# A change to a kernel

A Trainium2 kernel in Tile for eight cores. Each change is traced through the code before it is run; then its result is given, and at the end why.

## The inputs

From the reference program:

~~~python
D_MODEL = 1024
BATCH = 1
SEQ = 512
DEPTH = 1
HEAD_DIM = 64
A_HEADS = 8
A_KV_HEADS = 2
B_HEADS = 8
B_KV_HEADS = 2
WINDOW = 128
BLOCK = 128
GRID_W = 64
ROPE_THETA = 10000.0
N_EXPERTS = 32
TOP_K = 4
D_FF = 1024
MOE_BLOCK = 128
SWIGLU_LIMIT = 7.0
SWIGLU_ALPHA = 1.702
LN_EPS = 1e-5
RMS_EPS = 1e-6
NEG_INF = -1e30
DN_ALPHA = (2.0 * DEPTH) ** 0.25
DN_BETA = (8.0 * DEPTH) ** -0.25
A_Q = A_HEADS * HEAD_DIM
A_KV = A_KV_HEADS * HEAD_DIM
B_Q = B_HEADS * HEAD_DIM
B_KV = B_KV_HEADS * HEAD_DIM
IN_SPLITS = (A_Q, A_KV, A_KV, B_Q, B_KV, B_KV, D_MODEL, D_MODEL)
IN_WIDTH = sum(IN_SPLITS)
IN_OFFSETS = tuple(int(o) for o in np.cumsum(IN_SPLITS)[:-1])
ALIBI_SLOPES = tuple(2.0 ** (-8.0 * (h + 1) / A_HEADS) for h in range(A_HEADS))
kernel_name = "hybrid_window_grid_attn_moe_deepnorm"
~~~

The reference program's inputs, by name, type and shape, before any split over the cores:

~~~text
x: bfloat16 [1, 512, 1024]
ln0_g: bfloat16 [1024]
ln0_b: bfloat16 [1024]
w_in: bfloat16 [1, 1024, 3584]
a_sink: bfloat16 [1, 8]
b_q_norm: bfloat16 [1, 64]
b_k_norm: bfloat16 [1, 64]
w_branch_a: bfloat16 [1, 512, 1024]
w_branch_b: bfloat16 [1, 512, 1024]
w_out: bfloat16 [1, 1024, 1024]
ln1_g: bfloat16 [1, 1024]
ln1_b: bfloat16 [1, 1024]
w_router: bfloat16 [1, 1024, 32]
b_router: bfloat16 [1, 32]
w_gate: bfloat16 [1, 32, 1024, 1024]
b_gate: bfloat16 [1, 32, 1024]
w_up: bfloat16 [1, 32, 1024, 1024]
b_up: bfloat16 [1, 32, 1024]
w_down: bfloat16 [1, 32, 1024, 1024]
b_down: bfloat16 [1, 32, 1024]
ln2_g: bfloat16 [1, 1024]
ln2_b: bfloat16 [1, 1024]
~~~

## The kernel

This version passes the check below. Parts that the changes do not touch are left out, as marked.

~~~python
import numpy as np
import concourse.bass as bass
from concourse import mybir
F32 = mybir.dt.float32
BF = mybir.dt.bfloat16
ALU = mybir.AluOpType
ACTF = mybir.ActivationFunctionType
AX = mybir.AxisListType
CORES = ("core_a", "core_b", "hbm")
GROUP = [list(range(8))]
ALPHA = 2.0 ** 0.25
NEG = -1e30
CAP = 128
def input_shard_spec():
    e = (None, CORES, None, None)
    b = (None, CORES, None)
    return {"w_gate": e, "w_up": e, "w_down": e, "b_gate": b, "b_up": b}
def _tables():
    tok = np.arange(512)
    row, col = tok // 64, tok % 64
    inv = 10000.0 ** (-np.arange(16, dtype=np.float64) * (2.0 / 32))
    ang_r = (row[:, None] * inv[None, :]).reshape(4, 128, 16).transpose(1, 0, 2).reshape(128, 64)
# ... lines 23 to 27 left out
    ident = np.eye(128)
# ... lines 29 to 31 left out
    iota = np.tile(p[None, :], (128, 1)).astype(np.float64)
# ... lines 33 to 40 left out
    bias = np.stack([np.where(dist <= 128, -(2.0 ** -(h + 1)) * dist, NEG) for h in range(8)], 1)
    bias = bias.astype(np.float32).reshape(128, 8 * 384)
    return f32, bf, bias
def build(tc, ins, outs, dbg=None):
# ... lines 45 to 55 left out
    cst = es.enter_context(tc.tile_pool(name="cst", bufs=1))
    wpool = es.enter_context(tc.tile_pool(name="wp", bufs=13))
    es_p = ExitStack()
    ps = [es_p.enter_context(tc.tile_pool(name="psA", bufs=1, space=bass.MemoryType.PSUM))]
    nbufs = {"bank": 5, "sm": 2, "o": 1}
    def bank(shape, dt=F32, name="bank", tag="bank"):
        return ps[0].tile(shape, dt, name=name, tag=tag, bufs=nbufs[tag])
    def small(shape, dt=F32, name="small"):
        return bank(shape, dt, name, "sm")
    def unit(name):
        return [wpool.tile([128, 4, 1024], BF, name=f"{name}{i}", tag="unit") for i in range(2)]
    def dump(nm, ap):
        if dbg is not None and nm in dbg:
            nc.sync.dma_start(out=dbg[nm], in_=ap)
# ... lines 70 to 73 left out
    pa1 = es_1.enter_context(tc.tile_pool(name="pa1", bufs=1))
    pa = es_a.enter_context(tc.tile_pool(name="pa", bufs=1))
    xt = pa1.tile([128, 4, 1024], BF, name="xt")
    wi = pa1.tile([128, 8, 640], BF, name="wi")
    x_nat = x.rearrange("(t p) d -> p t d", p=128)
    def wslice(dst0, off, n):
        nc.sync.dma_start(out=wi[:, :, dst0:dst0 + n], in_=w_in[:, :, bass.ds(off, n)])
    tf = cst.tile([128, f32t.shape[1]], F32, name="tf")
    tb = cst.tile([128, bft.shape[1]], BF, name="tb")
    gbr = pa1.tile([16, 128], BF, name="gbr")
    gbr1 = pa1.tile([16, 128], BF, name="gbr1")
    grow = pa1.tile([1, 192], BF, name="grow")
# ... lines 86 to 98 left out
    wslice(384, 1536 + pid * 256, 256)
    nc.gpsimd.dma_start(out=grow[:, 0:64], in_=ins["b_q_norm"][0:1, :])
    nc.gpsimd.dma_start(out=grow[:, 64:128], in_=ins["b_k_norm"][0:1, :])
    nc.sync.dma_start(out=tf[:, 0:160], in_=f32_d[:, 0:160])
    nc.sync.dma_start(out=grow[:, 128:129], in_=ins["a_sink"][0:1, bass.ds(pid, 1)])
    biasA = cst.tile([128, 384], BF, name="biasA")
    nc.sync.dma_start(out=biasA[:], in_=bias_d[:, bass.ds(pid * 384, 384)])
    xo = cst.tile([128, 512], BF, name="xo")
    wr = cst.tile([128, 8, 32], BF, name="wr")
    brow = cst.tile([1, 32], BF, name="brow")
    bdn = cst.tile([32, 1024], BF, name="bdn")
    bgr = cst.tile([64, 128], BF, name="bgr")
    vrow = cst.tile([8, 512], BF, name="vrow")
    vb = [cst.tile([128, 512], BF, name=nm_) for nm_ in ("g0b", "b0b", "g1b", "b1b", "g2b", "b2b")]
    g0b, b0b, g1b, b1b, g2b, b2b = vb
    smalls = [(gbr1[0:8, :], ins["ln1_g"].rearrange("o (k p) -> (o k) p", p=128)),
              (gbr1[8:16, :], ins["ln1_b"].rearrange("o (k p) -> (o k) p", p=128)),
              (wr[:], ins["w_router"][0].rearrange("(k p) e -> p k e", p=128)),
              (tf[:, 160:416], f32_d[:, 160:416])]
    for h in range(2):
        smalls.append((xo[h * 64:(h + 1) * 64, :], x[bass.ds(pid * 64, 64), h * 512:(h + 1) * 512]))
    for n_ in range(2):
        for h in range(2):
            smalls.append((vb[n_][h * 64:(h + 1) * 64, :], vecs[n_][:, h * 512:(h + 1) * 512].broadcast_to([64, 512])))
    smalls.append((brow[:], ins["b_router"][:, :]))
    for n_ in range(4):
        smalls.append((vrow[2 * n_:2 * n_ + 2, :], vecs[n_ + 2].rearrange("o (h f) -> (o h) f", h=2)))
    smalls.append((tb[:, 384:896], bf_d[:, 384:896]))
    for i, nm in enumerate(("b_gate", "b_up")):
        smalls.append((bgr[i * 32:(i + 1) * 32, :], ins[nm][0].rearrange("e (f p) -> (e f) p", p=128)))
    smalls.append((bdn[:], ins["b_down"][0]))
    chain = []
    def stream(dst, src):
        d = nc.sync.dma_start(out=dst, in_=src)
        n_ = len(chain)
        depth = 8 if n_ < 18 else 3 if 27 <= n_ < 32 or 40 <= n_ < 46 else 4 if n_ < 76 else 6
        if len(chain) >= depth:
            tc.add_manual_dep(d.ins, chain[-depth].ins.name,
                              mybir.DependencyInfo(mybir.DependencyClass.Sync, mybir.DependencyReason.DATA),
                              reason="bounded backlog")
        chain.append(d)
        for _ in range(min(len(smalls), 1 + len(chain) % 2)):
            dst_, src_ = smalls.pop(0)
            nc.sync.dma_start(out=dst_, in_=src_)
    def stream_mat(dst, m):
        v = m.rearrange("(k p) n -> p k n", p=128)
        for k in range(8):
            stream(dst[k // 4][:, k % 4, :], v[:, k, :])
    wb = unit("wb")
    for h, nm in ((0, "w_branch_a"), (1, "w_branch_b")):
# ... lines 149 to 153 left out
    ident, selr, ones, tri, iota = [tb[:, i * 128:(i + 1) * 128] for i in range(5)]
# ... lines 155 to 158 left out
    mhalf = cst.tile([128, 8], F32, name="mhalf")
    nc.vector.memset(mhalf[:], -0.5)
    def rsqrt(o, v, n):
        nc.gpsimd.tensor_tensor(out=o, in0=v, in1=mhalf[:, 0:n], op=ALU.pow)
    xT = pa.tile([128, 8, 512], BF, name="xT")
    st6 = pa1.tile([128, 4, 2, 6], F32, name="st6")
    mv = pa1.tile([128, 4, 2], F32, name="mv")
    gcf = cst.tile([128, 4, 8], F32, name="gcf")
    gb4 = cst.tile([128, 8, 4], BF, name="gb4")
    nat = pa.tile([128, 4, 6, 64], BF, name="nat")
    kA = pa.tile([128, 512], BF, name="kA")
    nc.gpsimd.memset(nat[:, :, 5, :], 0.0)
    nc.gpsimd.memset(kA[64:128, :], 0.0)
    warm = cst.tile([1, 8], F32, name="warm")
# ... lines 173 to 178 left out
        nc.scalar.copy(out=xT[:, :, t * 128:(t + 1) * 128], in_=tp[:])
# ... lines 180 to 188 left out
    gqk = cst.tile([128, 2, 64], F32, name="gqk")
    nc.scalar.copy(out=gqk[:].rearrange("p a d -> p (a d)"), in_=gqs[:])
    for t in range(4):
        nc.vector.bn_aggr(out=mv[:, t, :], in_=st6[:, t, :, :])
    rstd = pa.tile([128, 4], F32, name="rstd")
    vep = pa1.tile([128, 4], F32, name="vep")
    sv = pa1.tile([128, 4, 3], F32, name="sv")
    nc.vector.tensor_scalar(out=vep[:], in0=mv[:, :, 1], scalar1=1e-5, scalar2=None, op0=ALU.add)
    nc.vector.tensor_scalar(out=sv[:, :, 0], in0=mv[:, :, 0], scalar1=-1.0, scalar2=None, op0=ALU.mult)
    wp_ = pa.tile([128, 8, 640], BF, name="wpr")
    wl = pa.tile([128, 8, 128], BF, name="wl")
# ... lines 200 to 204 left out
    st6r = pa1.tile([128, 4, 3, 2], BF, name="st6r")
# ... lines 206 to 209 left out
    shi = pa.tile([4, 640], BF, name="shi")
    slo = pa.tile([4, 640], BF, name="slo")
    def fold_act(c0, c1):
        for k in range(8):
            nc.scalar.activation(wp_[:, k, c0:c1], wi[:, k, c0:c1], ACTF.Copy, scale=gcf[:, 0, k:k + 1])
    def colsum(c0, c1):
        sA = small([4, 512], name="sA")
        n = c1 - c0
        for k in range(8):
            nc.tensor.matmul(sA[:, 0:n], lhsT=gb4[:, k, :], rhs=wi[:, k, c0:c1], start=(k == 0), stop=(k == 7))
        nc.scalar.copy(out=shi[:, c0:c1], in_=sA[:, 0:n])
        nc.vector.tensor_sub(out=slo[:, c0:c1], in0=sA[:, 0:n], in1=shi[:, c0:c1])
# ... lines 222 to 230 left out
    rows = pa.tile([6, 512], BF, name="rows")
    nc.scalar.copy(out=rows[:], in_=rp[:])
# ... lines 233 to 238 left out
    cosG = pa.tile([128, 4, 2, 64], F32, name="cosG")
    sinG = pa.tile([128, 4, 2, 64], F32, name="sinG")
    gsw = pa1.tile([128, 2, 64], F32, name="gsw")
# ... lines 242 to 245 left out
    for i in range(2):
        for tg, gsrc, dst in ((trig[0], gqk, cosG), (trig[1], gsw, sinG)):
            for b in range(2):
# ... lines 249 to 253 left out
                nc.gpsimd.tensor_mul(out=dst[:, :, i, b * 32:(b + 1) * 32].rearrange("p t (s j) -> p t s j", s=2), in0=tv, in1=gb_)
    def spread(i, dst):
        bp = bank([128, 512], name="bp")
        for h in range(2):
            nc.tensor.matmul(bp[h * 64:(h + 1) * 64, :], lhsT=ident[0:8, 2 * i + h:2 * i + h + 1].broadcast_to([8, 64]), rhs=vrow[:], start=True, stop=True)
        nc.scalar.copy(out=dst[:], in_=bp[:])
# ... lines 260 to 262 left out
    wrf = cst.tile([128, 8, 2, 32], F32, name="wrf")
    onesf = cst.tile([128, 128], F32, name="onesf")
    nc.gpsimd.memset(onesf[:], 1.0)
    epsr = cst.tile([1, 2, 2], F32, name="epsr")
# ... lines 267 to 271 left out
    pa2 = es_a.enter_context(tc.tile_pool(name="pa2", bufs=1, reuse_waits="tile"))
    R = pa.tile([128, 512], F32, name="R")
# ... lines 274 to 276 left out
    vt = pa.tile([128, 4, 128], BF, name="vt")
    sq = pa.tile([128, 4, 2, 64], F32, name="sq")
    ms = pa.tile([128, 4, 2], F32, name="ms")
    fs = pa.tile([128, 4, 2], F32, name="fs")
    t1 = pa.tile([128, 4, 128], F32, name="t1")
    t2 = pa.tile([128, 4, 128], F32, name="t2")
    qk = pa.tile([128, 4, 2, 64], F32, name="qk", tag="sq")
    for hh in range(2):
        hs = slice(hh * 2, hh * 2 + 2)
# ... lines 286 to 289 left out
        sg = sinG[:, hs].rearrange("p t q (b s j) -> p t (q b) s j", s=2, j=16)
# ... lines 291 to 304 left out
    qkA = pa.tile([128, 512], BF, name="qkA")
    def colproj(c0):
        pt = bank([128, 512], name="pt")
        for k in range(8):
            nc.tensor.matmul(pt[:], lhsT=wp_[:, k, c0:c0 + 128], rhs=xT[:, k, :], start=(k == 0), stop=False)
        for sx in (shi, slo):
            nc.tensor.matmul(pt[:], lhsT=sx[:, c0:c0 + 128], rhs=rows[0:4, :], start=False, stop=(sx is slo))
        return pt
# ... lines 313 to 317 left out
    sink = cst.tile([128, 1], F32, name="sink")
    nc.vector.tensor_copy(out=sink[:], in_=skp[:])
    nsink = cst.tile([128, 1], F32, name="nsink")
# ... lines 321 to 325 left out
    def span(kind, t):
        if kind == "B":
            return 0, 4
        return max(t - 1, 0), min(t + 2, 4)
# ... lines 330 to 343 left out
    def attend1(i):
# ... lines 345 to 347 left out
        nm = pa2.tile([128, 1], F32, name="nm", bufs=4)
        mx = pa2.tile([128, 1], F32, name="mx", bufs=4)
# ... lines 350 to 355 left out
        sm = pa2.tile([128, 1], F32, name="sm", bufs=4)
        nc.scalar.activation(pr[:, 0:n], sc[:, 0:n], ACTF.Exp, bias=nm[:, 0:1], accum_out=sm[:, 0:1])
        if kind == "A":
            es_ = pa2.tile([128, 1], F32, name="es_", bufs=2)
            nc.scalar.activation(es_[:], sink[:], ACTF.Exp, bias=nm[:, 0:1])
        soft[i] = (pr, sm, es_ if kind == "A" else None)
    def attend2(i):
# ... lines 363 to 365 left out
        pr, sm, es_ = soft.pop(i)
# ... lines 367 to 370 left out
        ri = pa2.tile([128, 1], F32, name="ri", bufs=4)
# ... lines 372 to 376 left out
        nc.scalar.copy(out=pS[:, 0:nk, :], in_=pT[:, 0:nk, :])
# ... lines 378 to 380 left out
    scx = pa1.tile([128, 4, 1024], BF, name="scx", tag="xt")
    gat = scx[:, 0, :].rearrange("p (i f) -> p i f", i=2)
    grecv = scx[:, 1, :].rearrange("p (r i f) -> p r i f", r=8, i=2)
    def gate(i):
        pg = colproj(384 + 128 * i)
        gt = pa2.tile([128, 512], F32, name="gt", tag="gt", bufs=2)
        nc.vector.tensor_mul(out=gt[:], in0=pg[:], in1=R[:])
        return gt
# ... lines 389 to 392 left out
    wsc.append(pa1.tile([128, 10, 512], BF, name="wsc", tag="wi"))
# ... lines 394 to 397 left out
    nc.scalar.copy(out=nat[:, :, 0:2, :], in_=qk[:, :, 0, :].unsqueeze(2).broadcast_to([128, 4, 2, 64]))
    nc.scalar.copy(out=nat[:, :, 2, :], in_=qk[:, :, 1, :])
# ... lines 400 to 409 left out
    for i, (c, nm_) in enumerate(((0, "qT"), (2, "kT"), (4, "qlT"))):
# ... lines 411 to 413 left out
        tl = pa.tile([128, 512], BF, name=nm_)
# ... lines 415 to 449 left out
    def stats(nm, me, nq, ei):
        pm = bank([128, 2], name="pm")
        nc.tensor.matmul(pm[:], lhsT=onesf[0:1, :], rhs=epsr[:, ei, :], start=True, stop=False)
        for q in range(nq):
            nc.tensor.matmul(pm[:], lhsT=halfm, rhs=me[:, q, :], start=False, stop=(q == nq - 1))
        nmu = cst.tile([128, 1], F32, name=nm + "nmu")
        var = cst.tile([128, 1], F32, name=nm + "var")
        rr = cst.tile([128, 1], F32, name=nm + "rr")
        nc.vector.tensor_scalar(out=nmu[:], in0=pm[:, 0:1], scalar1=-1.0, scalar2=None, op0=ALU.mult)
        nc.vector.scalar_tensor_tensor(out=var[:], in0=nmu[:], scalar=pm[:, 0:1], in1=pm[:, 1:2], op0=ALU.mult, op1=ALU.add)
        rsqrt(rr[:], var[:], 1)
        return nmu, rr
    qs = [slice(q * 256, q * 256 + 256) for q in range(2)]
    def add_stats(nm, dst, ops, ei):
        me = cst.tile([128, 2, 2], F32, name=nm + "me")
        sqj = cst.tile([128, 512], BF, name=nm + "sq", tag="sqj")
        for q in range(2):
            in0, sc_, in1 = ops(qs[q])
            nc.vector.scalar_tensor_tensor(out=dst[:, qs[q]], in0=in0, scalar=sc_, in1=in1, op0=ALU.mult, op1=ALU.add, accum_out=me[:, q, 0:1])
            nc.scalar.activation(sqj[:, qs[q]], dst[:, qs[q]], ACTF.Square, accum_out=me[:, q, 1:2])
        return me
# ... lines 471 to 476 left out
    rsc = cst.tile([64, 2, 32], F32, name="rsc")
    nc.scalar.copy(out=rsc[:], in_=scp[:])
    me0 = cst.tile([128, 1, 2], F32, name="me0")
    xoj = cst.tile([128, 512], BF, name="xoj", tag="sqj2")
    xoq = cst.tile([128, 512], BF, name="xoq", tag="sqj")
# ... lines 482 to 484 left out
    h0a = cst.tile([128, 512], F32, name="h0a", tag="ha")
# ... lines 486 to 494 left out
    for n4 in range(2):
# ... lines 496 to 503 left out
        m1 = pa2.tile([128, 4, 64], F32, name="m1", tag="m1", bufs=2)
        m2_ = pa2.tile([128, 4, 64], F32, name="m2_", tag="m2", bufs=2)
# ... lines 506 to 512 left out
    pre = pa2.tile([128, 512], F32, name="pre")
# ... lines 514 to 518 left out
    hT = pa2.tile([128, 4, 128], F32, name="hT", tag="gt", bufs=2)
    nc.vector.tensor_copy(out=hT[:, 0:2], in_=ht[0][:])
    nc.scalar.copy(out=hT[:, 2:4], in_=ht[1][:])
    h1 = cst.tile([128, 512], F32, name="h1")
    h1b = cst.tile([128, 512], BF, name="h1b")
    nc.vector.scalar_tensor_tensor(out=h1[:], in0=pre[:], scalar=nmu1[:, 0:1], in1=g1b[:], op0=ALU.add, op1=ALU.mult)
    lg = bank([64, 32], name="lg")
    for h in range(2):
        for j in range(4):
            nc.tensor.matmul(lg[:], lhsT=hT[:, j, h * 64:(h + 1) * 64], rhs=wrf[:, h * 4 + j, 0, :], start=(h == 0 and j == 0), stop=(h == 1 and j == 3))
    lgs = cst.tile([64, 32], F32, name="lgs")
    nc.vector.scalar_tensor_tensor(out=lgs[:], in0=rsc[:, 0, :], scalar=nmu1[0:64, 0:1], in1=lg[:], op0=ALU.mult, op1=ALU.add)
    nc.vector.scalar_tensor_tensor(out=lgs[:], in0=lgs[:], scalar=rr1[0:64, 0:1], in1=rsc[:, 1, :], op0=ALU.mult, op1=ALU.add)
    es_p.close()
    ps[0] = es.enter_context(tc.tile_pool(name="psB", bufs=1, space=bass.MemoryType.PSUM))
    nbufs["bank"] = 8
    es_a.close()
    es_1.close()
    pb = es.enter_context(tc.tile_pool(name="pb", bufs=1, reuse_waits="tile"))
    xs = pb.tile([128, 8, 4, 128], BF, name="xs")
    h1all = pb.tile([128, 4, 1024], BF, name="h1all")
    cx = pb.tile([128, 4, 4], F32, name="cx")
    rsr = [pb.tile([128, 4, 512], BF, name=f"rsr{h}") for h in range(2)]
    top = cst.tile([64, 8], F32, name="top")
    nc.vector.max(out=top[:], in_=lgs[:])
    ntop = cst.tile([64, 1], F32, name="ntop")
    nc.vector.tensor_scalar(out=ntop[:], in0=top[:, 0:1], scalar1=-1.0, scalar2=None, op0=ALU.mult)
    ex = cst.tile([64, 32], F32, name="ex")
    nc.scalar.activation(ex[:], lgs[:], ACTF.Exp, bias=ntop[:, 0:1])
    nc.vector.scalar_tensor_tensor(out=h1b[:], in0=h1[:], scalar=rr1[:, 0:1], in1=b1b[:], op0=ALU.mult, op1=ALU.add)
    exm = cst.tile([64, 32], F32, name="exm")
    esum = cst.tile([64, 1], F32, name="esum")
    nc.vector.scalar_tensor_tensor(out=exm[:], in0=lgs[:], scalar=top[:, 3:4], in1=ex[:], op0=ALU.is_ge, op1=ALU.mult, accum_out=esum[:, 0:1])
    nc.vector.reciprocal(out=esum[:], in_=esum[:])
    comb = cst.tile([64, 32], F32, name="comb")
# ... lines 554 to 557 left out
    for h in range(2):
        hs = slice(h * 512, (h + 1) * 512)
        with tc.collective(replica_groups=GROUP, shared_outs=[h1all[:, :, hs]], sems=1, stream=f"h{h}") as cc:
            inc = cc.remote_dma_broadcast_einops(h1all[:, :, hs], h1b[h * 64:(h + 1) * 64, :], remote_sem=cc.sems[0],
                                                 repeat="R (t p) f -> S (R p) t f", sizes={"p": 16})
            cc.wait_inc(cc.sems[0], inc, acquire=[h1all[:, :, hs]])
    ctp = bank([32, 64], name="ctp")
    nc.tensor.transpose(ctp[:], comb[:], identf[0:64, 0:64])
    ctb = cst.tile([32, 64], BF, name="ctb")
    nc.scalar.copy(out=ctb[:], in_=ctp[:])
    h1a = cst.tile([128, 512], F32, name="h1a", tag="ha")
    tc.keep_in_program_order(nc.vector.scalar_tensor_tensor(out=h1[:], in0=h1[:], scalar=rr1[:, 0:1], in1=b1b[:], op0=ALU.mult, op1=ALU.add))
    nc.scalar.mul(h1a[:], h1[:], ALPHA)
    gu = [[pb.tile([128, 8, 128], BF, name=f"gu{i}{b}") for b in range(2)] for i in range(2)]
    for i in range(2):
        for b in range(2):
            tc.keep_in_program_order(nc.vector.memset(gu[i][b][:], 0.0))
    yTs = [pb.tile([128, 4, 128], BF, name=f"yT{h}") for h in range(2)]
    for h in range(2):
        nc.gpsimd.memset(yTs[h][:], 0.0)
    heat = bank([128, 512], name="heat")
    spread(2, g2b)
    spread(3, b2b)
    for i in range(4):
        nc.tensor.matmul(heat[:], lhsT=ident, rhs=g1b[:], start=True, stop=True)
    msk = pb.tile([128, 4, 4], BF, name="msk")
    nc.vector.tensor_scalar(out=msk[:], in0=cx[:], scalar1=0.0, scalar2=None, op0=ALU.is_gt)
    cm = pb.tile([128, 4, 4], BF, name="cm")
# ... lines 586 to 588 left out
    rk = bank([128, 20], name="rk")
    fl = lambda a: a.rearrange("p t e -> p (t e)")
    nc.tensor.matmul(rk[:, 0:16], lhsT=tri, rhs=fl(msk[:]), start=True, stop=False)
    nc.tensor.matmul(rk[:, 0:16], lhsT=ones, rhs=fl(cm[:]), start=False, stop=True)
    nc.tensor.matmul(rk[:, 16:20], lhsT=ones, rhs=cm[:, 3, :], start=True, stop=False)
    nc.tensor.matmul(rk[:, 16:20], lhsT=ones, rhs=msk[:, 3, :], start=False, stop=True)
    for i in range(4):
        tc.keep_in_program_order(nc.tensor.matmul(heat[:], lhsT=tri, rhs=g1b[:], start=True, stop=True))
    cnt = pb.tile([1, 5], mybir.dt.int32, name="cnt")
    nc.vector.tensor_scalar(out=cnt[:, 0:4], in0=rk[0:1, 16:20], scalar1=1.0, scalar2=float(CAP), op0=ALU.max, op1=ALU.min)
    nc.vector.reduce_max(out=cnt[:, 4:5], in_=rk[0:1, 16:20], axis=AX.X)
    rnk = pb.tile([128, 4, 4], F32, name="rnk")
    bigm = pb.tile([128, 4, 4], F32, name="bigm")
    nc.vector.tensor_scalar(out=bigm[:], in0=msk[:], scalar1=-1024.0, scalar2=1024.0, op0=ALU.mult, op1=ALU.add)
    nc.vector.tensor_add(out=fl(rnk[:]), in0=rk[:, 0:16], in1=fl(bigm[:]))
    engs = (nc.tensor, nc.scalar, nc.vector)
    sel = [pb.tile([128, 4, 128], BF, name=f"sel{t}") for t in range(4)]
    for t in range(4):
        for e in range(4):
            nc.vector.tensor_scalar(out=sel[t][:, e, :], in0=iota, scalar1=rnk[:, t, e:e + 1], scalar2=None, op0=ALU.is_equal)
    shp = {}
    lds, ns = nc.values_load_multi_w_load_instructions(cnt[0:1, 0:4], engines=[g.engine for g in engs], min_val=1, max_val=128,
        skip_runtime_bounds_check_because="the vector engine clamps the counts to [1, CAP] before the load")
    for eng in engs:
        for e in range(4):
            shp[eng, e] = eng.shape_register(e)
            eng.move_shape([shp[eng, e]], [[(1, ns[e])]])
    top_cnt = nc.values_load(cnt[0:1, 4:5], min_val=0, max_val=512)
    dyn = lambda eng, e, ap: ap.shape_from_register(shp[eng, e])
    cxb = pb.tile([128, 4, 4], BF, name="cxb")
    cxl = pb.tile([128, 4, 4], BF, name="cxl")
    nc.vector.tensor_copy(out=cxb[:], in_=cx[:])
    nc.vector.tensor_sub(out=cxl[:], in0=cx[:], in1=cxb[:])
    for k in range(8):
        px = bank([128, 4, 128], name="px")
        for e in range(4):
            for t in range(4):
                nc.tensor.matmul(dyn(nc.tensor, e, px[:, e, :]), lhsT=h1all[:, t, k * 128:(k + 1) * 128], rhs=dyn(nc.tensor, e, sel[t][:, e, :]), start=(t == 0), stop=(t == 3))
        for e in range(4):
            eng = nc.scalar if k % 2 else nc.vector
            o_, i_ = dyn(eng, e, xs[:, k, e, :]), dyn(eng, e, px[:, e, :])
            if k % 2:
                nc.scalar.activation(o_, i_, ACTF.Copy)
            else:
                nc.vector.tensor_copy(out=o_, in_=i_)
    wsl = pb.tile([128, 4], F32, name="wsl")
    wps = bank([128, 4], name="wps")
    for e in range(4):
        for t in range(4):
            nc.tensor.matmul(wps[:, e:e + 1], lhsT=sel[t][:, e, :], rhs=cxb[:, t, e:e + 1], start=(t == 0), stop=False)
            nc.tensor.matmul(wps[:, e:e + 1], lhsT=sel[t][:, e, :], rhs=cxl[:, t, e:e + 1], start=False, stop=(t == 3))
    nc.vector.tensor_scalar(out=wsl[:], in0=wps[:], scalar1=0.5, scalar2=None, op0=ALU.mult)
    selT = pb.tile([128, 4, 4, 128], BF, name="selT")
    bgf = cst.tile([128, 2, 4, 8], F32, name="bgf")
    bgp = bank([128, 64], BF, name="bgp")
    nc.tensor.transpose(bgp[:], bgr[:], ident[0:64, 0:64])
    nc.vector.tensor_copy(out=bgf[:].rearrange("p i e f -> p (i e f)"), in_=bgp[:])
    ys = pb.tile([128, 4, 1024], BF, name="ys")
    part = pb.tile([128, 4, 1024], BF, name="part", tag="xs")
    pacc = pb.tile([128, 4, 1024], BF, name="pacc")
    acts, downs = {}, {}
    def load_gu(e):
        wg, wu = unit(f"wg{e}"), unit(f"wu{e}")
        stream_mat(wg, ins["w_gate"][0, e])
        stream_mat(wu, ins["w_up"][0, e])
        return wg, wu
    def load_d(e):
        wd = unit(f"wd{e}")
        v = ins["w_down"][0, e].rearrange("(k p) n -> p k n", p=128)
        if e < 3:
            stream_mat(wd, ins["w_down"][0, e])
            downs[e] = lambda f, h: wd[f // 4][:, f % 4, h * 512:(h + 1) * 512]
        else:
            hv = [w_[:].rearrange("p k n -> p (k n)").rearrange("p (f n) -> p f n", f=8) for w_ in wd]
            for h in range(2):
                for q in range(4):
                    stream(hv[h][:, 2 * q:2 * q + 2, :], v[:, 2 * q:2 * q + 2, h * 512:(h + 1) * 512])
            downs[e] = lambda f, h: hv[h][:, f, :]
    def proj(e, i, w_, dst, f4):
        pg = bank([128, 4, 128], name="pg")
        for f in range(4):
            ff = f4 * 4 + f
            for k in range(8):
                nc.tensor.matmul(dyn(nc.tensor, e, pg[:, f, :]), lhsT=w_[k // 4][:, k % 4, ff * 128:(ff + 1) * 128],
                                 rhs=dyn(nc.tensor, e, xs[:, k, e, :]), start=(k == 0), stop=(k == 7))
        for f in range(4):
            ff = f4 * 4 + f
            if i == 1 and f >= 2:
                nc.scalar.activation(dyn(nc.scalar, e, dst[:, ff, :]), dyn(nc.scalar, e, pg[:, f, :]), ACTF.Identity, bias=bgf[:, i, e, ff:ff + 1])
            else:
                nc.vector.tensor_scalar(out=dyn(nc.vector, e, dst[:, ff, :]), in0=dyn(nc.vector, e, pg[:, f, :]),
                                        scalar1=bgf[:, i, e, ff:ff + 1], scalar2=7.0, op0=ALU.add, op1=ALU.min)
    def gate(e, wg):
        g2 = gu[0][e % 2]
        th = pb.tile([128, 8, 128], BF, name="th", bufs=2)
        for f4 in range(2):
            fs_ = slice(f4 * 4, f4 * 4 + 4)
            proj(e, 0, wg, g2, f4)
            nc.scalar.activation(th[:, fs_], g2[:, fs_], ACTF.Tanh, scale=0.851)
            nc.vector.scalar_tensor_tensor(out=th[:, fs_], in0=th[:, fs_], scalar=1.0, in1=g2[:, fs_], op0=ALU.add, op1=ALU.mult)
        acts[e] = th
    def up(e, wu):
        u2, th = gu[1][e % 2], acts[e]
        at = pb.tile([128, 8, 128], BF, name="at", bufs=2)
        uc = pb.tile([128, 8, 128], BF, name="uc", bufs=2)
        for f4 in range(2):
            fs_ = slice(f4 * 4, f4 * 4 + 4)
            proj(e, 1, wu, u2, f4)
            nc.vector.tensor_scalar(out=uc[:, fs_], in0=u2[:, fs_], scalar1=7.0, scalar2=-7.0, op0=ALU.min, op1=ALU.max)
            nc.vector.scalar_tensor_tensor(out=at[:, fs_], in0=uc[:, fs_], scalar=1.0, in1=th[:, fs_], op0=ALU.add, op1=ALU.mult)
        acts[e] = at
    def gate_up(e):
        wg, wu = load_gu(e)
        gate(e, wg)
        up(e, wu)
    def down(e, h):
        py = bank([128, 512], name="py")
        for f in range(8):
            nc.tensor.matmul(py[:], lhsT=acts[e][:, f, :], rhs=downs[e](f, h), start=(f == 0), stop=(f == 7))
        nc.scalar.activation(ys[:, e, h * 512:(h + 1) * 512], py[:], ACTF.Identity, scale=wsl[:, e:e + 1])
    def down_t(e, h):
        pyT = bank([128, 4, 128], name="pyT")
        for nb in range(4):
            for f in range(8):
                nc.tensor.matmul(dyn(nc.tensor, e, pyT[:, nb, :]), lhsT=downs[e](f, h)[:, nb * 128:(nb + 1) * 128],
                                 rhs=dyn(nc.tensor, e, acts[e][:, f, :]), start=(f == 0), stop=(f == 7))
        for nb in range(4):
            if nb % 2:
                nc.scalar.activation(dyn(nc.scalar, e, yTs[h][:, nb, :]), dyn(nc.scalar, e, pyT[:, nb, :]), ACTF.Copy)
            else:
                nc.vector.tensor_copy(out=dyn(nc.vector, e, yTs[h][:, nb, :]), in_=dyn(nc.vector, e, pyT[:, nb, :]))
    def turn(e, h):
        py = bank([128, 4, 128], BF, name="py")
        for nb in range(4):
            nc.tensor.transpose(py[:, nb, :], yTs[h][:, nb, :], ident)
        nc.scalar.activation(ys[:, e, h * 512:(h + 1) * 512], py[:].rearrange("p a b -> p (a b)"), ACTF.Identity, scale=wsl[:, e:e + 1])
    def transp(e):
        pt_ = bank([128, 4, 128], BF, name="pt_")
        for t in range(4):
            nc.tensor.transpose(pt_[:, t, :], sel[t][:, e, :], ident)
        nc.scalar.copy(out=selT[:, e], in_=pt_[:])
    def combine(es_, h, dst, prev):
        for t in range(4):
            po = bank([128, 512], name="po")
            if prev is not None:
                nc.tensor.matmul(po[:], lhsT=ident, rhs=prev[:, t, h * 512:(h + 1) * 512], start=True, stop=False)
            for e in es_:
                nc.tensor.matmul(po[:], lhsT=selT[:, e, t, :], rhs=ys[:, e, h * 512:(h + 1) * 512], start=(prev is None and e == es_[0]), stop=(e == es_[-1]))
            (nc.scalar.copy if t % 2 else nc.vector.tensor_copy)(out=dst[:, t, h * 512:(h + 1) * 512], in_=po[:])
    gate_up(0)
    transp(0)
    transp(1)
    gate_up(1)
    load_d(0)
    transp(2)
    transp(3)
    for h in range(2):
        down_t(0, h)
    wg2, wu2 = load_gu(2)
    gate(2, wg2)
    for h in range(2):
        turn(0, h)
    load_d(1)
    for h in range(2):
        down_t(1, h)
    up(2, wu2)
    for h in range(2):
        turn(1, h)
    load_d(2)
    wg3, wu3 = load_gu(3)
    load_d(3)
    for h in range(2):
        down_t(2, h)
    gate(3, wg3)
    for h in range(2):
        turn(2, h)
    combine((0, 1, 2), 0, pacc, None)
    up(3, wu3)
    combine((0, 1, 2), 1, pacc, None)
    ovf = unit("ovf")[0]
    xc = gu[0][0]
    sc_sel, sc_selT = gu[1][0][:, 0:4, :], gu[1][0][:, 4:8, :]
    wdb = ovf[:, 0, :]
    wgb, wub = [ovf[:, i, :].rearrange("p (k n) -> p k n", k=8) for i in (1, 2)]
    yc = ovf[:, 3, :]
    tmp = pb.tile([128, 8, 128], BF, name="tmp", tag="uc", bufs=2)
    rsh = pb.tile([128, 4], F32, name="rsh")
    wsc1 = pb.tile([128, 1], F32, name="wsc1")
    cwe = pb.tile([128, 2, 4], BF, name="cwe")
    bge = pb.tile([128, 2, 8], F32, name="bge")
    with tc.If(top_cnt > CAP):
        with tc.For_i(0, 4, 1) as e:
            one = bass.ds(e, 1)
            nc.vector.tensor_copy(out=rsh[:].unsqueeze(2), in_=rnk[:, :, one])
            nc.vector.tensor_copy(out=cwe[:, 0].unsqueeze(2), in_=cxb[:, :, one])
            nc.vector.tensor_copy(out=cwe[:, 1].unsqueeze(2), in_=cxl[:, :, one])
            nc.vector.tensor_copy(out=bge[:].unsqueeze(2), in_=bgf[:, :, one, :])
            with tc.For_i(0, (top_cnt - 1) // CAP, 1):
                nc.vector.tensor_scalar(out=rsh[:], in0=rsh[:], scalar1=-float(CAP), scalar2=None, op0=ALU.add)
                for t in range(4):
                    nc.vector.tensor_scalar(out=sc_sel[:, t, :], in0=iota, scalar1=rsh[:, t:t + 1], scalar2=None, op0=ALU.is_equal)
                wp1 = bank([128, 1], name="wp1")
                for t in range(4):
                    nc.tensor.matmul(wp1[:], lhsT=sc_sel[:, t, :], rhs=cwe[:, 0, t:t + 1], start=(t == 0), stop=False)
                    nc.tensor.matmul(wp1[:], lhsT=sc_sel[:, t, :], rhs=cwe[:, 1, t:t + 1], start=False, stop=(t == 3))
                nc.vector.tensor_copy(out=wsc1[:], in_=wp1[:])
                for k4 in range(2):
                    px = bank([128, 4, 128], name="px")
                    for k in range(4):
                        for t in range(4):
                            nc.tensor.matmul(px[:, k, :], lhsT=h1all[:, t, (k4 * 4 + k) * 128:(k4 * 4 + k + 1) * 128], rhs=sc_sel[:, t, :], start=(t == 0), stop=(t == 3))
                    nc.vector.tensor_copy(out=xc[:, k4 * 4:k4 * 4 + 4, :], in_=px[:])
                pt_ = bank([128, 4, 128], BF, name="pt_")
                for t in range(4):
                    nc.tensor.transpose(pt_[:, t, :], sc_sel[:, t, :], ident)
                nc.scalar.copy(out=sc_selT, in_=pt_[:])
                py = [bank([128, 512], name=f"py{h}") for h in range(2)]
                for f in range(8):
                    fs_ = slice(f * 128, (f + 1) * 128)
                    nc.sync.dma_start(out=wgb, in_=ins["w_gate"][0, one].rearrange("o (k p) n -> p (o k) n", p=128)[:, :, fs_])
                    nc.sync.dma_start(out=wub, in_=ins["w_up"][0, one].rearrange("o (k p) n -> p (o k) n", p=128)[:, :, fs_])
                    nc.sync.dma_start(out=wdb, in_=ins["w_down"][0, one].rearrange("o p n -> (o p) n")[fs_, :])
                    pg = bank([128, 2, 128], name="pg")
                    for i, w_ in enumerate((wgb, wub)):
                        for k in range(8):
                            nc.tensor.matmul(pg[:, i, :], lhsT=w_[:, k, :], rhs=xc[:, k, :], start=(k == 0), stop=(k == 7))
                        nc.vector.tensor_scalar(out=tmp[:, i, :], in0=pg[:, i, :], scalar1=bge[:, i, f:f + 1], scalar2=7.0, op0=ALU.add, op1=ALU.min)
                    nc.scalar.activation(tmp[:, 2, :], tmp[:, 0, :], ACTF.Tanh, scale=0.851)
                    nc.vector.tensor_scalar(out=tmp[:, 1, :], in0=tmp[:, 1, :], scalar1=-7.0, scalar2=1.0, op0=ALU.max, op1=ALU.add)
                    nc.vector.scalar_tensor_tensor(out=tmp[:, 2, :], in0=tmp[:, 2, :], scalar=1.0, in1=tmp[:, 0, :], op0=ALU.add, op1=ALU.mult)
                    nc.vector.scalar_tensor_tensor(out=tmp[:, 3, :], in0=tmp[:, 1, :], scalar=0.5, in1=tmp[:, 2, :], op0=ALU.mult, op1=ALU.mult)
                    for h in range(2):
                        nc.tensor.matmul(py[h][:], lhsT=tmp[:, 3, :], rhs=wdb[:, h * 512:(h + 1) * 512], start=(f == 0), stop=(f == 7))
                for h in range(2):
                    nc.scalar.activation(yc[:, h * 512:(h + 1) * 512], py[h][:], ACTF.Identity, scale=wsc1[:, 0:1])
                for t in range(4):
                    for h in range(2):
                        hs = slice(h * 512, (h + 1) * 512)
                        po = bank([128, 512], name="po")
                        nc.tensor.matmul(po[:], lhsT=sc_selT[:, t, :], rhs=yc[:, hs], start=True, stop=True)
                        nc.vector.tensor_add(out=pacc[:, t, hs], in0=po[:], in1=pacc[:, t, hs])
    for h in range(2):
        down(3, h)
        combine((3,), h, part, pacc)
        with tc.collective(replica_groups=GROUP, shared_outs=[rsr[h][:]], sems=1, stream=f"r{h}") as cc:
            inc = cc.remote_dma_broadcast_einops(rsr[h][:], part[:, :, h * 512:(h + 1) * 512], remote_sem=cc.sems[0],
# ... lines 835 to 837 left out
    for h in range(2):
        hs = slice(h * 64, (h + 1) * 64)
        nc.tensor.matmul(acc[hs, :], lhsT=ctb[:], rhs=bdn[:, h * 512:(h + 1) * 512], start=True, stop=False)
        for q in range(2):
            for t in range(4):
                cs = slice(q * 256, (q + 1) * 256)
                nc.tensor.matmul(acc[hs, cs], lhsT=selt[:, t, :], rhs=rsr[h][:, t, cs], start=False, stop=(q == 1 and t == 3))
    fin = pb.tile([128, 512], F32, name="fin")
    me2 = add_stats("l2", fin, lambda c: (acc[:, c], 1.0, h1a[:, c]), 0)
    nmu2, rr2 = stats("l2", me2, 2, 0)
    fo = pb.tile([128, 512], BF, name="fo")
# ... lines 849 to 851 left out
    ev = pb.tile([128, 8, 512], BF, name="ev", tag="h1all")
# ... lines 853 to 861 left out
    es.close()
def kernel(tc, ins, outs):
    build(tc, ins, outs)
~~~

## The check

Each version is built for the chip and then run in the instruction-level simulator with its race detector on. The run must end, and the outputs must be finite and agree with the reference within bounds. A version can fail by a data race, a semaphore race, a deadlock, NaN or inf, wrong values, a read of memory that it has not written, or a refusal by the build. The simulator fills memory that was never written with NaN and refuses most reads of bytes that still belong to an earlier tile. Tile gives a tile its slot at its first write; tiles of one tag take their slots in the order in which the code first writes them, while other ready work may be reordered; a deadlock over slots is found when the kernel is built.

## Change 1, to the kernel above

~~~diff
--- before.py
+++ after.py
@@ -108,6 +108,7 @@
     brow = cst.tile([1, 32], BF, name="brow")
     bdn = cst.tile([32, 1024], BF, name="bdn")
     bgr = cst.tile([64, 128], BF, name="bgr")
+    brows = cst.tile([8, 1024], BF, name="brows")
     vrow = cst.tile([8, 512], BF, name="vrow")
     vb = [cst.tile([128, 512], BF, name=nm_) for nm_ in ("g0b", "b0b", "g1b", "b1b", "g2b", "b2b")]
     g0b, b0b, g1b, b1b, g2b, b2b = vb
@@ -126,6 +127,7 @@
     smalls.append((tb[:, 384:896], bf_d[:, 384:896]))
     for i, nm in enumerate(("b_gate", "b_up")):
         smalls.append((bgr[i * 32:(i + 1) * 32, :], ins[nm][0].rearrange("e (f p) -> (e f) p", p=128)))
+        smalls.append((brows[i * 4:(i + 1) * 4, :], ins[nm][0]))
     smalls.append((bdn[:], ins["b_down"][0]))
     chain = []
     def stream(dst, src):
@@ -535,7 +537,7 @@
     es_a.close()
     es_1.close()
     pb = es.enter_context(tc.tile_pool(name="pb", bufs=1, reuse_waits="tile"))
-    xs = pb.tile([128, 8, 4, 128], BF, name="xs")
+    xs = pb.tile([128, 4, 8, 128], BF, name="xs")
     h1all = pb.tile([128, 4, 1024], BF, name="h1all")
     cx = pb.tile([128, 4, 4], F32, name="cx")
     rsr = [pb.tile([128, 4, 512], BF, name=f"rsr{h}") for h in range(2)]
@@ -569,12 +571,13 @@
     tc.keep_in_program_order(nc.vector.scalar_tensor_tensor(out=h1[:], in0=h1[:], scalar=rr1[:, 0:1], in1=b1b[:], op0=ALU.mult, op1=ALU.add))
     nc.scalar.mul(h1a[:], h1[:], ALPHA)
     gu = [[pb.tile([128, 8, 128], BF, name=f"gu{i}{b}") for b in range(2)] for i in range(2)]
-    for i in range(2):
-        for b in range(2):
-            tc.keep_in_program_order(nc.vector.memset(gu[i][b][:], 0.0))
     yTs = [pb.tile([128, 4, 128], BF, name=f"yT{h}") for h in range(2)]
     for h in range(2):
         nc.gpsimd.memset(yTs[h][:], 0.0)
+    at3 = pb.tile([128, 8, 128], BF, name="at3")
+    nc.gpsimd.memset(at3[:], 0.0)
+    onehot = pb.tile([8, 8, 128], BF, name="onehot")
+    nc.gpsimd.tensor_copy(out=onehot[:], in_=ident[0:8, 0:8].unsqueeze(2).broadcast_to([8, 8, 128]))
     heat = bank([128, 512], name="heat")
     spread(2, g2b)
     spread(3, b2b)
@@ -612,32 +615,34 @@
     for eng in engs:
         for e in range(4):
             shp[eng, e] = eng.shape_register(e)
-            eng.move_shape([shp[eng, e]], [[(1, ns[e])]])
+        pat = [[(1, ns[e])] if eng is nc.tensor else [(1, ns[e]), (128, 4)] for e in range(4)]
+        eng.move_shape([shp[eng, e] for e in range(4)], pat)
     top_cnt = nc.values_load(cnt[0:1, 4:5], min_val=0, max_val=512)
     dyn = lambda eng, e, ap: ap.shape_from_register(shp[eng, e])
     cxb = pb.tile([128, 4, 4], BF, name="cxb")
     cxl = pb.tile([128, 4, 4], BF, name="cxl")
     nc.vector.tensor_copy(out=cxb[:], in_=cx[:])
     nc.vector.tensor_sub(out=cxl[:], in0=cx[:], in1=cxb[:])
-    for k in range(8):
-        px = bank([128, 4, 128], name="px")
+    def gather(e):
+        for k4 in range(2):
+            px = bank([128, 4, 128], name="px")
+            for k in range(4):
+                kk = k4 * 4 + k
+                for t in range(4):
+                    nc.tensor.matmul(dyn(nc.tensor, e, px[:, k, :]), lhsT=h1all[:, t, kk * 128:(kk + 1) * 128], rhs=dyn(nc.tensor, e, sel[t][:, e, :]), start=(t == 0), stop=(t == 3))
+            o_ = xs[:, e, k4 * 4:k4 * 4 + 4, :]
+            if k4:
+                nc.scalar.activation(dyn(nc.scalar, e, o_), dyn(nc.scalar, e, px[:]), ACTF.Copy)
+            else:
+                nc.vector.tensor_copy(out=dyn(nc.vector, e, o_), in_=dyn(nc.vector, e, px[:]))
+    wsl = pb.tile([128, 4], F32, name="wsl")
+    def slot_weights():
+        wps = bank([128, 4], name="wps")
         for e in range(4):
             for t in range(4):
-                nc.tensor.matmul(dyn(nc.tensor, e, px[:, e, :]), lhsT=h1all[:, t, k * 128:(k + 1) * 128], rhs=dyn(nc.tensor, e, sel[t][:, e, :]), start=(t == 0), stop=(t == 3))
-        for e in range(4):
-            eng = nc.scalar if k % 2 else nc.vector
-            o_, i_ = dyn(eng, e, xs[:, k, e, :]), dyn(eng, e, px[:, e, :])
-            if k % 2:
-                nc.scalar.activation(o_, i_, ACTF.Copy)
-            else:
-                nc.vector.tensor_copy(out=o_, in_=i_)
-    wsl = pb.tile([128, 4], F32, name="wsl")
-    wps = bank([128, 4], name="wps")
-    for e in range(4):
-        for t in range(4):
-            nc.tensor.matmul(wps[:, e:e + 1], lhsT=sel[t][:, e, :], rhs=cxb[:, t, e:e + 1], start=(t == 0), stop=False)
-            nc.tensor.matmul(wps[:, e:e + 1], lhsT=sel[t][:, e, :], rhs=cxl[:, t, e:e + 1], start=False, stop=(t == 3))
-    nc.vector.tensor_scalar(out=wsl[:], in0=wps[:], scalar1=0.5, scalar2=None, op0=ALU.mult)
+                nc.tensor.matmul(wps[:, e:e + 1], lhsT=sel[t][:, e, :], rhs=cxb[:, t, e:e + 1], start=(t == 0), stop=False)
+                nc.tensor.matmul(wps[:, e:e + 1], lhsT=sel[t][:, e, :], rhs=cxl[:, t, e:e + 1], start=False, stop=(t == 3))
+        nc.vector.tensor_scalar(out=wsl[:], in0=wps[:], scalar1=0.5, scalar2=None, op0=ALU.mult)
     selT = pb.tile([128, 4, 4, 128], BF, name="selT")
     bgf = cst.tile([128, 2, 4, 8], F32, name="bgf")
     bgp = bank([128, 64], BF, name="bgp")
@@ -664,38 +669,38 @@
                 for q in range(4):
                     stream(hv[h][:, 2 * q:2 * q + 2, :], v[:, 2 * q:2 * q + 2, h * 512:(h + 1) * 512])
             downs[e] = lambda f, h: hv[h][:, f, :]
-    def proj(e, i, w_, dst, f4):
+    def proj(e, i, w_, f4):
         pg = bank([128, 4, 128], name="pg")
         for f in range(4):
             ff = f4 * 4 + f
+            fs_ = slice(ff * 128, (ff + 1) * 128)
+            nc.tensor.matmul(dyn(nc.tensor, e, pg[:, f, :]), lhsT=brows[:, fs_], rhs=dyn(nc.tensor, e, onehot[:, i * 4 + e, :]), start=True, stop=False)
             for k in range(8):
-                nc.tensor.matmul(dyn(nc.tensor, e, pg[:, f, :]), lhsT=w_[k // 4][:, k % 4, ff * 128:(ff + 1) * 128],
-                                 rhs=dyn(nc.tensor, e, xs[:, k, e, :]), start=(k == 0), stop=(k == 7))
-        for f in range(4):
-            ff = f4 * 4 + f
-            if i == 1 and f >= 2:
-                nc.scalar.activation(dyn(nc.scalar, e, dst[:, ff, :]), dyn(nc.scalar, e, pg[:, f, :]), ACTF.Identity, bias=bgf[:, i, e, ff:ff + 1])
-            else:
-                nc.vector.tensor_scalar(out=dyn(nc.vector, e, dst[:, ff, :]), in0=dyn(nc.vector, e, pg[:, f, :]),
-                                        scalar1=bgf[:, i, e, ff:ff + 1], scalar2=7.0, op0=ALU.add, op1=ALU.min)
+                nc.tensor.matmul(dyn(nc.tensor, e, pg[:, f, :]), lhsT=w_[k // 4][:, k % 4, fs_],
+                                 rhs=dyn(nc.tensor, e, xs[:, e, k, :]), start=False, stop=(k == 7))
+        return pg
     def gate(e, wg):
         g2 = gu[0][e % 2]
         th = pb.tile([128, 8, 128], BF, name="th", bufs=2)
+        dv = lambda ap: dyn(nc.vector, e, ap)
         for f4 in range(2):
             fs_ = slice(f4 * 4, f4 * 4 + 4)
-            proj(e, 0, wg, g2, f4)
-            nc.scalar.activation(th[:, fs_], g2[:, fs_], ACTF.Tanh, scale=0.851)
-            nc.vector.scalar_tensor_tensor(out=th[:, fs_], in0=th[:, fs_], scalar=1.0, in1=g2[:, fs_], op0=ALU.add, op1=ALU.mult)
+            pg = proj(e, 0, wg, f4)
+            nc.vector.tensor_scalar(out=dv(g2[:, fs_]), in0=dv(pg[:]), scalar1=7.0, scalar2=None, op0=ALU.min)
+            nc.scalar.activation(dyn(nc.scalar, e, th[:, fs_]), dyn(nc.scalar, e, g2[:, fs_]), ACTF.Tanh, scale=0.851)
+        for f4 in range(2):
+            fs_ = slice(f4 * 4, f4 * 4 + 4)
+            nc.vector.scalar_tensor_tensor(out=dv(th[:, fs_]), in0=dv(th[:, fs_]), scalar=1.0, in1=dv(g2[:, fs_]), op0=ALU.add, op1=ALU.mult)
         acts[e] = th
     def up(e, wu):
-        u2, th = gu[1][e % 2], acts[e]
-        at = pb.tile([128, 8, 128], BF, name="at", bufs=2)
-        uc = pb.tile([128, 8, 128], BF, name="uc", bufs=2)
+        uc, th = gu[1][e % 2], acts[e]
+        at = at3 if e == 3 else pb.tile([128, 8, 128], BF, name="at", bufs=2)
+        dv = lambda ap: dyn(nc.vector, e, ap)
         for f4 in range(2):
             fs_ = slice(f4 * 4, f4 * 4 + 4)
-            proj(e, 1, wu, u2, f4)
-            nc.vector.tensor_scalar(out=uc[:, fs_], in0=u2[:, fs_], scalar1=7.0, scalar2=-7.0, op0=ALU.min, op1=ALU.max)
-            nc.vector.scalar_tensor_tensor(out=at[:, fs_], in0=uc[:, fs_], scalar=1.0, in1=th[:, fs_], op0=ALU.add, op1=ALU.mult)
+            pg = proj(e, 1, wu, f4)
+            nc.vector.tensor_scalar(out=dv(uc[:, fs_]), in0=dv(pg[:]), scalar1=7.0, scalar2=-7.0, op0=ALU.min, op1=ALU.max)
+            nc.vector.scalar_tensor_tensor(out=dv(at[:, fs_]), in0=dv(uc[:, fs_]), scalar=1.0, in1=dv(th[:, fs_]), op0=ALU.add, op1=ALU.mult)
         acts[e] = at
     def gate_up(e):
         wg, wu = load_gu(e)
@@ -712,11 +717,10 @@
             for f in range(8):
                 nc.tensor.matmul(dyn(nc.tensor, e, pyT[:, nb, :]), lhsT=downs[e](f, h)[:, nb * 128:(nb + 1) * 128],
                                  rhs=dyn(nc.tensor, e, acts[e][:, f, :]), start=(f == 0), stop=(f == 7))
-        for nb in range(4):
-            if nb % 2:
-                nc.scalar.activation(dyn(nc.scalar, e, yTs[h][:, nb, :]), dyn(nc.scalar, e, pyT[:, nb, :]), ACTF.Copy)
-            else:
-                nc.vector.tensor_copy(out=dyn(nc.vector, e, yTs[h][:, nb, :]), in_=dyn(nc.vector, e, pyT[:, nb, :]))
+        if h:
+            nc.scalar.activation(dyn(nc.scalar, e, yTs[h][:]), dyn(nc.scalar, e, pyT[:]), ACTF.Copy)
+        else:
+            nc.vector.tensor_copy(out=dyn(nc.vector, e, yTs[h][:]), in_=dyn(nc.vector, e, pyT[:]))
     def turn(e, h):
         py = bank([128, 4, 128], BF, name="py")
         for nb in range(4):
@@ -730,48 +734,56 @@
     def combine(es_, h, dst, prev):
         for t in range(4):
             po = bank([128, 512], name="po")
-            if prev is not None:
+            if prev is not None and t % 2:
                 nc.tensor.matmul(po[:], lhsT=ident, rhs=prev[:, t, h * 512:(h + 1) * 512], start=True, stop=False)
             for e in es_:
-                nc.tensor.matmul(po[:], lhsT=selT[:, e, t, :], rhs=ys[:, e, h * 512:(h + 1) * 512], start=(prev is None and e == es_[0]), stop=(e == es_[-1]))
-            (nc.scalar.copy if t % 2 else nc.vector.tensor_copy)(out=dst[:, t, h * 512:(h + 1) * 512], in_=po[:])
+                nc.tensor.matmul(po[:], lhsT=selT[:, e, t, :], rhs=ys[:, e, h * 512:(h + 1) * 512], start=((prev is None or t % 2 == 0) and e == es_[0]), stop=(e == es_[-1]))
+            hs = slice(h * 512, (h + 1) * 512)
+            if t % 2:
+                nc.scalar.copy(out=dst[:, t, hs], in_=po[:])
+            elif prev is None:
+                nc.vector.tensor_copy(out=dst[:, t, hs], in_=po[:])
+            else:
+                nc.vector.tensor_add(out=dst[:, t, hs], in0=po[:], in1=prev[:, t, hs])
+    gather(0)
+    gather(1)
     gate_up(0)
-    transp(0)
-    transp(1)
+    slot_weights()
+    gather(2)
+    gather(3)
     gate_up(1)
     load_d(0)
-    transp(2)
-    transp(3)
     for h in range(2):
         down_t(0, h)
     wg2, wu2 = load_gu(2)
     gate(2, wg2)
     for h in range(2):
         turn(0, h)
+    for e in range(4):
+        transp(e)
     load_d(1)
+    up(2, wu2)
     for h in range(2):
         down_t(1, h)
-    up(2, wu2)
-    for h in range(2):
-        turn(1, h)
     load_d(2)
     wg3, wu3 = load_gu(3)
     load_d(3)
     for h in range(2):
+        turn(1, h)
+    for h in range(2):
         down_t(2, h)
     gate(3, wg3)
     for h in range(2):
         turn(2, h)
-    combine((0, 1, 2), 0, pacc, None)
-    up(3, wu3)
-    combine((0, 1, 2), 1, pacc, None)
+    for h in range(2):
+        combine((0, 1, 2), h, pacc, None)
     ovf = unit("ovf")[0]
     xc = gu[0][0]
     sc_sel, sc_selT = gu[1][0][:, 0:4, :], gu[1][0][:, 4:8, :]
     wdb = ovf[:, 0, :]
     wgb, wub = [ovf[:, i, :].rearrange("p (k n) -> p k n", k=8) for i in (1, 2)]
     yc = ovf[:, 3, :]
-    tmp = pb.tile([128, 8, 128], BF, name="tmp", tag="uc", bufs=2)
+    tmp = pb.tile([128, 8, 128], BF, name="tmp", tag="at", bufs=2)
     rsh = pb.tile([128, 4], F32, name="rsh")
     wsc1 = pb.tile([128, 1], F32, name="wsc1")
     cwe = pb.tile([128, 2, 4], BF, name="cwe")
@@ -805,9 +817,9 @@
                 py = [bank([128, 512], name=f"py{h}") for h in range(2)]
                 for f in range(8):
                     fs_ = slice(f * 128, (f + 1) * 128)
-                    nc.sync.dma_start(out=wgb, in_=ins["w_gate"][0, one].rearrange("o (k p) n -> p (o k) n", p=128)[:, :, fs_])
-                    nc.sync.dma_start(out=wub, in_=ins["w_up"][0, one].rearrange("o (k p) n -> p (o k) n", p=128)[:, :, fs_])
-                    nc.sync.dma_start(out=wdb, in_=ins["w_down"][0, one].rearrange("o p n -> (o p) n")[fs_, :])
+                    nc.gpsimd.dma_start(out=wgb, in_=ins["w_gate"][0, one].rearrange("o (k p) n -> p (o k) n", p=128)[:, :, fs_])
+                    nc.gpsimd.dma_start(out=wub, in_=ins["w_up"][0, one].rearrange("o (k p) n -> p (o k) n", p=128)[:, :, fs_])
+                    nc.gpsimd.dma_start(out=wdb, in_=ins["w_down"][0, one].rearrange("o p n -> (o p) n")[fs_, :])
                     pg = bank([128, 2, 128], name="pg")
                     for i, w_ in enumerate((wgb, wub)):
                         for k in range(8):
@@ -827,6 +839,7 @@
                         po = bank([128, 512], name="po")
                         nc.tensor.matmul(po[:], lhsT=sc_selT[:, t, :], rhs=yc[:, hs], start=True, stop=True)
                         nc.vector.tensor_add(out=pacc[:, t, hs], in0=po[:], in1=pacc[:, t, hs])
+    up(3, wu3)
     for h in range(2):
         down(3, h)
         combine((3,), h, part, pacc)
~~~

### Trace

1. Diff inventory, in order.
 - `brows` [8,1024] BF added in `cst`, filled by two new entries of `smalls`.
 - `xs` goes from [128,8,4,128] to [128,4,8,128].
 - Four `gu` memsets removed; `at3` (zeroed) and `onehot` [8,8,128] added on gpsimd.
 - Shape registers: one `move_shape` per engine; scalar and vector get `[(1, n), (128, 4)]`.
 - `gather(e)` and `slot_weights()` become functions.
 - `proj` adds the bias by a matmul and returns `pg`; `gate`, `up`, `down_t` use four-block dynamic accesses; tag `uc` disappears.
 - `combine` adds `prev` on vector for even t.
 - Call order changes; `tmp` moves to tag `at`.
 - Three overflow DMAs move to gpsimd; `up(3, wu3)` moves behind the If.

2. `brows`: who writes it before `proj` reads it? The old list held 4+2+4+1+4+1+2+1 = 19 entries, now 21. `stream` pops 2,1,2,1..., so sixteen calls pop 24. `gate_up(0)` runs `load_gu(0)`, which is sixteen streams, before `gate(0, wg)`. Even with no earlier pops all 21 entries are issued in code before the first `lhsT=brows[:, fs_]`. Rows `i*4:(i+1)*4` for i=0,1 fill all 8 partitions. Tile orders the matmul behind both DMAs.

3. The second `bgr` entry moves from 18th to 19th, and `bgr` is transposed before `load_gu(0)`. Are enough entries popped by then? The w_branch streams stand in lines left out. The passing code needs at least 18 pops there; sixteen streams would give 24, and eight would give 12, too few for the old code without a drain in the omitted lines. Only a count of exactly 18, from twelve streams, would break. This remains a small open risk that nothing printed confirms.

4. Bias matmul: `onehot[p, j, c] = ident[p, j]`. For i=1, e=2 the row index is 6, so the product gives `brows[6, ff*128+m]`, the up bias of expert 2. K=8 on partitions 0 to 7 for both operands. `start=True` there, then k=0..7 with `start=False` and the stop at k=7. The four f groups share one bank, but each closes before the next starts. The Trainium skill's PSUM page says a start clears bits over the bank, not data, so f=0's finished columns survive f=1's start. The first n columns have their bits set by the bias matmul and accumulate afterwards.

5. Shapes: does `(128, 4)` fit every vector and scalar operand? `px`, `pg`, `pyT`, `yTs` are [128,4,128]: block step 128. `g2`, `uc`, `th`, `at` are [128,8,128], sliced by four blocks: step 128. `xs[:, e, k4*4:k4*4+4, :]` steps 128 too, thanks to the new layout; in the old one it would have been 512. Tensor keeps `[(1, n)]`, and its operands are all one block. Whichever dimension is walked first, source and destination pair identically. All partitions still come from dim 0.

6. Removed memsets: does anything read `gu` past n? Take n=37. `g2` columns 0..36 of each block are written; Tanh and the later multiply read 0..36. `uc` likewise. `th` and `at` hold 37 written columns; `down_t` reads `acts[e][:, f, :]` through `dyn`, again 37. The full-width reader is `down(3, h)`, whose `lhsT=acts[3][:, f, :]` takes 128 columns. That tile is `at3`, memset whole, with its first n columns written afterwards. `turn` reads `yTs` whole, memset to zero and later holding older finite values; `wsl` is zero for empty slots. `xs` past n is never read. No unwritten byte is consumed.

7. The overflow branch uses `xc = gu[0][0]` and `gu[1][0]`. Without the memsets, `xc` is written fully by two k4 copies, `sc_sel` by four t writes, `sc_selT` by the scalar copy, each before its reads. `up(3)` now follows, using `gu[1][1]` and the th of expert 3: disjoint from both.

8. Tags. `at`, two slots: expert 0, 1, 2, then `tmp`. Expert 2 waits for expert 0, last read in `down_t(0, h)`, which precedes `up(2, wu2)`. `tmp` waits for expert 1, last read in `down_t(1, h)`, before the If. `th`: 3 follows 1, consumed by `up(1)`. `part` shares tag `xs`; the last `xs` reader is `up(3)`, before `combine((3,), ...)`. No wait points at later code.

9. Weight units, 13 slots: wb 0-1, wo 2-3, wg0 4-5, wu0 6-7, wg1 8-9, wu1 10-11, wd0 12-13, wg2 14-15, wu2 16-17, wd1 18-19, wd2 20-21, wg3 22-23, wu3 24-25, wd3 26-27, ovf 28. At the If, wu3 and wd3 stay live: four slots. Unit 28 in rotation would take unit 15, wg2, consumed by `gate(2, wg2)`. In rotation unit 27 would wait for 14, the same consumer, printed earlier. The deadlock question closes.

10. Reordered readers: `slot_weights()` precedes `turn(0, h)`; all `transp` calls precede the first `combine`; `turn(0)` precedes `down_t(1)`, `turn(1)` precedes `down_t(2)`. `combine` with prev: even t starts at e=3 and adds `pacc` on vector with one PSUM input; odd t keeps the identity matmul. Each sums `prev` exactly once.

11. gpsimd DMAs: BF to BF, DRAM to SBUF, legal on that queue by the skill's DMA page. No PSUM operand is on gpsimd; `onehot`, `ident` and `at3` are SBUF. Loop write-after-read on `wgb` is tracked by Tile as before.

12. Space: in `pb`, `uc` frees 4096 bytes, while `at3` and `onehot` take 2048 each: net 0. `cst` grows by 2048 bytes for `brows`, alive in both phases. The total is not formed here; the footprint is large, so a refusal is possible but not shown.

13. Arithmetic: min(pg,7) after bias equals the old add-then-min; up clamps to ±7 either way; the 0.5 remains in `wsl`. Only rounding moves slightly.

14. The forecast is a pass. The riskiest access is the full-width `acts[3]` read, closed by `nc.gpsimd.memset(at3[:], 0.0)`. Remaining doubt lies in SBUF room and the unseen pop count.

Verdict before the run: it passes the check (chance of passing: 77 in 100).

### Result

The version was refused by the build.

~~~text
AssertionError: this matmul with shape_from_register operands is refused. Verified on hardware, with 128 partitions in rhs and in out at tile_position (0, 0): bf16 without a perf_mode; fp8 DoubleRow / DoubleRowSwInterleave without is_transpose. Got perf_mode=None, rhs dtype bfloat16, 8 partitions in rhs and 128 in out at (0, 0), is_transpose=false on TRN2
~~~

## Trying a fix

The message refuses a register-shaped matmul: verified only with 128 partitions in rhs and out, it got 8 in rhs and 128 in out. Change 1's bias matmul in `proj` sets it off: its rhs is `onehot`, [8, 8, 128]. Step 4 missed this limit. Static operands suffice, since every reader of `pg` stops at n; padding `brows` needs zeroed rows.

The same slip, `dyn` on an untried form, likely sits in both `scalar_tensor_tensor` calls of `gate` and `up`: the passing kernel uses `dyn` only on matmul, `tensor_scalar`, `tensor_copy` and `activation`. Made static, they read 128 columns of `g2`, `uc` and `th`, so `gu` needs its memsets back and Tanh must write `th` whole. The four-block `tensor_scalar` calls stay dynamic.

~~~diff
--- before.py
+++ after.py
@@ -572,4 +572,7 @@
     nc.scalar.mul(h1a[:], h1[:], ALPHA)
     gu = [[pb.tile([128, 8, 128], BF, name=f"gu{i}{b}") for b in range(2)] for i in range(2)]
+    for i in range(2):
+        for b in range(2):
+            tc.keep_in_program_order(nc.vector.memset(gu[i][b][:], 0.0))
     yTs = [pb.tile([128, 4, 128], BF, name=f"yT{h}") for h in range(2)]
     for h in range(2):
@@ -675,5 +678,5 @@
             ff = f4 * 4 + f
             fs_ = slice(ff * 128, (ff + 1) * 128)
-            nc.tensor.matmul(dyn(nc.tensor, e, pg[:, f, :]), lhsT=brows[:, fs_], rhs=dyn(nc.tensor, e, onehot[:, i * 4 + e, :]), start=True, stop=False)
+            nc.tensor.matmul(pg[:, f, :], lhsT=brows[:, fs_], rhs=onehot[:, i * 4 + e, :], start=True, stop=False)
             for k in range(8):
                 nc.tensor.matmul(dyn(nc.tensor, e, pg[:, f, :]), lhsT=w_[k // 4][:, k % 4, fs_],
@@ -688,8 +691,8 @@
             pg = proj(e, 0, wg, f4)
             nc.vector.tensor_scalar(out=dv(g2[:, fs_]), in0=dv(pg[:]), scalar1=7.0, scalar2=None, op0=ALU.min)
-            nc.scalar.activation(dyn(nc.scalar, e, th[:, fs_]), dyn(nc.scalar, e, g2[:, fs_]), ACTF.Tanh, scale=0.851)
+            nc.scalar.activation(th[:, fs_], g2[:, fs_], ACTF.Tanh, scale=0.851)
         for f4 in range(2):
             fs_ = slice(f4 * 4, f4 * 4 + 4)
-            nc.vector.scalar_tensor_tensor(out=dv(th[:, fs_]), in0=dv(th[:, fs_]), scalar=1.0, in1=dv(g2[:, fs_]), op0=ALU.add, op1=ALU.mult)
+            nc.vector.scalar_tensor_tensor(out=th[:, fs_], in0=th[:, fs_], scalar=1.0, in1=g2[:, fs_], op0=ALU.add, op1=ALU.mult)
         acts[e] = th
     def up(e, wu):
@@ -701,5 +704,5 @@
             pg = proj(e, 1, wu, f4)
             nc.vector.tensor_scalar(out=dv(uc[:, fs_]), in0=dv(pg[:]), scalar1=7.0, scalar2=-7.0, op0=ALU.min, op1=ALU.max)
-            nc.vector.scalar_tensor_tensor(out=dv(at[:, fs_]), in0=dv(uc[:, fs_]), scalar=1.0, in1=dv(th[:, fs_]), op0=ALU.add, op1=ALU.mult)
+            nc.vector.scalar_tensor_tensor(out=at[:, fs_], in0=uc[:, fs_], scalar=1.0, in1=th[:, fs_], op0=ALU.add, op1=ALU.mult)
         acts[e] = at
     def gate_up(e):
~~~

The bias matmul starts 128 static columns and the eight dynamic matmuls add to the first n, as `acc` starts wider than its later matmuls. Both `scalar_tensor_tensor` calls take plain operands. Zeroed `gu` makes every column of `th` and `at` finite; those of `at` past n meet zero weights in `wsl` or are never read. No byte is added. SBUF room for the change itself and the unseen pop count remain the risk. Chance of passing: 79 in 100.

The patched version passed the check.

The patched version passed; it was not run on a chip. The static bias matmul cures the fault: its output and both its inputs are plain access patterns. No printed run tested the static `scalar_tensor_tensor` calls and Tanh or the returned `gu` memsets alone, so their need is unproven. They give up the change's aim of dropping those memsets and limiting these operations to n columns. The memset of `at3` is now redundant, since `up` writes it whole.

## Why change 1 failed

The rule comes from the message: a bf16 matmul whose operands take their shape from a register is accepted only in the form verified on hardware, without a `perf_mode` and with 128 partitions in rhs and in out at tile_position (0, 0). Before the change, `proj` added the bias while reading PSUM, through `scalar1=bgf[:, i, e, ff:ff + 1]` or `bias=`, and every matmul under `dyn` had 128 partitions in both. The first `proj` call, in `gate_up(0)`, is the likely place of the stop.

On a chip. The build refuses this version, so no program exists and nothing reaches a chip.

The trace in hindsight. Step 4 went wrong. It wrote "K=8 on partitions 0 to 7 for both operands" and otherwise tested only row selection and the accumulation bits, so the legality of an 8-partition moving operand with a shape register was assumed. Step 5 passed tensor with "Tensor keeps `[(1, n)]`, and its operands are all one block", leaving the partition count unasked. Small-K matmuls such as `rhs=vrow[:]` in `spread` use no `dyn`, a contrast that could have raised the question; the exact limit is known only from the message.

Step 3 holds as a count: the second `bgr` entry moves from 18th to 19th, and twelve `stream` calls would give exactly 18 pops if nothing else pops. Step 12's net zero in `pb` holds per partition. The patched version keeps those tiles and that order of `smalls` and passed, so neither doubt was a fault. Step 14 was wrong: it forecast a pass and called the `acts[3]` read the riskiest access, while the refusal came from the bias matmul.

To carry over. When a change adds a matmul whose operands go through `shape_from_register`, check it against the whole form that the builder's message names: the dtype with its `perf_mode` and `is_transpose`, the tile position, and 128 partitions in rhs and in out. The free-dimension pattern alone does not settle it.
